# A change to a kernel

A Trainium2 kernel in Tile. Each change is traced through the code before it is run; then its result is given, and at the end why.

## The inputs

From the reference program:

~~~python
D_MODEL = 1024
BATCH = 1
SEQ = 256
DEPTH = 1
MIX_WIDTH = D_MODEL
HGRN_WIDTH = MIX_WIDTH // 2
HGRN_HEADS = 4
HGRN_HEAD_DIM = HGRN_WIDTH // HGRN_HEADS
HGRN_CHUNK = 64
POOL_WIDTH = MIX_WIDTH - HGRN_WIDTH
POOL_WINDOWS = (2, 4, 8, 16)
POOL_GROUP = POOL_WIDTH // len(POOL_WINDOWS)
IN_PROJ_WIDTH = 4 * HGRN_WIDTH + POOL_WIDTH
N_MEM = 256
XATTN_HEADS = 4
XATTN_HEAD_DIM = D_MODEL // XATTN_HEADS
N_EXPERTS = 32
TOP_K = 4
D_EXPERT = D_MODEL
SWIGLU_LIMIT = 7.0
SWIGLU_ALPHA = 1.702
MOE_BLOCK = 256
DEEPNORM_ALPHA = (2.0 * DEPTH) ** 0.25
DEEPNORM_BETA = (8.0 * DEPTH) ** -0.25
LN_EPS = 1e-5
RMS_EPS = 1e-6
kernel_name = "hgrn2_pool_memxattn_moe_deepnorm"
_drawn_inputs = setup_inputs
def setup_inputs(seed: int = 0) -> dict:
    key = jax.random.key(seed)
    ks = jax.random.split(key, 24)
    f32 = jnp.float32
    nrm = lambda k, shape, s: jax.random.normal(k, shape, f32) * s
    L, D, E, F = DEPTH, D_MODEL, N_EXPERTS, D_EXPERT
    return {
        "x": nrm(ks[0], (BATCH, SEQ, D), 1.0),
        "mem": nrm(ks[1], (BATCH, N_MEM, D), 1.0),
        "w_in": nrm(ks[2], (L, D, IN_PROJ_WIDTH), D ** -0.5),
        "lb_logits": nrm(ks[3], (L + 1, HGRN_WIDTH), 1.0),
        "hgrn_norm_w": 1.0 + nrm(ks[4], (L, HGRN_WIDTH), 0.02),
        "w_pool": nrm(ks[5], (L, len(POOL_WINDOWS), POOL_GROUP, POOL_GROUP), POOL_GROUP ** -0.5),
        "pool_scale": 1.0 + nrm(ks[6], (L, POOL_WIDTH), 0.1),
        "w_out": nrm(ks[7], (L, MIX_WIDTH, D), MIX_WIDTH ** -0.5 * DEEPNORM_BETA),
        "ln1_w": 1.0 + nrm(ks[8], (L, D), 0.02),
        "ln1_b": nrm(ks[9], (L, D), 0.02),
        "w_xq": nrm(ks[10], (L, D, D), D ** -0.5),
        "w_xk": nrm(ks[11], (L, D, D), D ** -0.5),
        "w_xv": nrm(ks[12], (L, D, D), D ** -0.5 * DEEPNORM_BETA),
        "w_xo": nrm(ks[13], (L, D, D), D ** -0.5 * DEEPNORM_BETA),
        "ln2_w": 1.0 + nrm(ks[14], (L, D), 0.02),
        "ln2_b": nrm(ks[15], (L, D), 0.02),
        "w_router": nrm(ks[16], (L, D, E), D ** -0.5),
        "b_router": nrm(ks[17], (L, E), 0.01),
        "w1": nrm(ks[18], (L, E, D, 2 * F), D ** -0.5),
        "b1": nrm(ks[19], (L, E, 2 * F), 0.02),
        "w2": nrm(ks[20], (L, E, F, D), F ** -0.5 * DEEPNORM_BETA),
        "b2": nrm(ks[21], (L, E, D), 0.02),
        "ln3_w": 1.0 + nrm(ks[22], (L, D), 0.02),
        "ln3_b": nrm(ks[23], (L, D), 0.02),
    }
def setup_inputs(seed=0):
    import zlib
    import numpy as np
    out = dict(_drawn_inputs(seed))
    spreads = {}
    factors = {'hgrn_norm_w': 3.66,
     'b_router': 3.906,
     'b1': 8.0,
     'b2': 6.47,
     'ln3_w': 2.827,
     'ln3_b': 2.91}
    for name, (base, spread) in spreads.items():
        noise = np.random.default_rng([zlib.crc32(name.encode()), seed]).standard_normal(out[name].shape)
        drawn = base * np.exp(spread * noise) if base else spread * noise
        out[name] = __import__('jax').numpy.asarray(drawn.astype(out[name].dtype))
    for name, factor in factors.items():
        out[name] = (out[name] * factor).astype(out[name].dtype)
    return out
~~~

## The kernel

This version passes the check below. Parts that the changes do not touch are left out, as marked.

~~~python
from contextlib import ExitStack
import concourse.bass as bass
import concourse.tile as tile
from concourse import mybir
from concourse._compat import with_exitstack
F32 = mybir.dt.float32
F32R = mybir.dt.float32r
BF16 = mybir.dt.bfloat16
I32 = mybir.dt.int32
U32 = mybir.dt.uint32
AF = mybir.ActivationFunctionType
ALU = mybir.AluOpType
AX = mybir.AxisListType
T, D, HD = 256, 1024, 128
NE, FE, CAP = 32, 1024, 64
XH = 4
ALPHA = 2.0 ** 0.25
# ... lines 18 to 89 stand in the diff
        return self
    def __call__(self, *args, **kwargs):
        return self
    def __getitem__(self, item):
        return self
    def __enter__(self):
        return self
# ... lines 97 to 107 stand in the diff
         b_router, w1, b1, w2, b2, ln3_w, ln3_b, out):
    nc = tc.nc
    V, S, G, PE = nc.vector, nc.scalar, nc.gpsimd, nc.tensor
    cst = ctx.enter_context(tc.tile_pool(name="cst", bufs=1))
    sm = ctx.enter_context(tc.tile_pool(name="sm", bufs=2))
    pe_pool = ctx.enter_context(tc.tile_pool(name="pick", bufs=1))
    pp = ctx.enter_context(tc.tile_pool(name="psum", bufs=8, space=bass.MemoryType.PSUM))
    count, box = [0], {"last_load": Blank()}
    def bank(shape=(128, 512)):
        count[0] += 1
        full = pp.tile([128, 512], F32, name=f"ps{count[0]}", tag="ps")
        if tuple(shape) == (128, 512):
            return full
        if len(shape) == 3:
            return full.rearrange("p (a b) -> p a b", a=shape[1])
        return full[: shape[0], : shape[1]]
    def dma(src):
        return lambda t: nc.sync.dma_start(out=t, in_=src)
    def wide(w, c0, c1, k0, k1):
        return w[0].rearrange("(k p) n -> p k n", p=128)[:, k0:k1, c0:c1]
    def last_w2(src):
        def go(t):
            box["last_load"] = nc.sync.dma_start(out=t, in_=src)
        return go
    def ln_src(w, b):
        def go(t):
            nc.sync.dma_start(out=t[:, 0, :], in_=w[0:1, :].to_broadcast([128, D]))
            nc.sync.dma_start(out=t[:, 1, :], in_=b[0:1, :].to_broadcast([128, D]))
        return go
    def halves(src):
        def go(t):
            n = t.shape[1] // 2
# ... lines 140 to 156 stand in the diff
            for n in range(4):
                r0 = row + 32 * (n % 2)
                nc.sync.dma_start(out=t[r0:r0 + 32, n // 2, :], in_=b1[0, :, 512 * n:512 * n + 512])
    def last_xv(src):
        def go(t):
            dma(src)(t)
            small_matrices()
        return go
    def last_f(src):
        def go(t):
            halves(src)(t)
            small_vectors()
        return go
    ring.load("x", [128, 2, D], halves(x[0].rearrange("(c p) d -> p c d", p=128)))
    ring.load("mem", [128, 2, D], dma(mem[0].rearrange("(c p) d -> p c d", p=128)))
    blocks = ("q", "f", "i", "g", "p", "xq0", "xq1")
    for b, name in enumerate(blocks[:5]):
        for j in range(2):
            src = wide(w_in, 512 * b, 512 * b + 512, 4 * j, 4 * j + 4)
            ring.load((name, j), [128, 4, 512], (dma if name != "f" else halves if j == 0 else last_f)(src))
    for name, w in (("xk", w_xk), ("xv", w_xv), ("out", w_out), ("xo", w_xo)):
        for j in range(4):
            src = wide(w, 0, D, 2 * j, 2 * j + 2)
            ring.load((name, j), [128, 2, D], last_xv(src) if (name, j) == ("xv", 3) else dma(src))
    for b in range(2):
        for j in range(2):
            ring.load((f"xq{b}", j), [128, 4, 512], dma(wide(w_xq, 512 * b, 512 * b + 512, 4 * j, 4 * j + 4)))
    ring.load("wpl", [128, 4, 128], dma(w_pool[0].rearrange("g c d -> c g d")))
# ... lines 185 to 197 stand in the diff
    xt = ring.take("x")
    ones = cst.tile([128, 128], BF16, name="ones")
    G.memset(ones, 1.0)
    mt_ = ring.get([128, 2048], I32)
    mf_ = mt_.bitcast(F32)
# ... lines 203 to 206 left out
    G.iota(idx, pattern=[[1, 128]], base=0, channel_multiplier=0)
    pidx = cst.tile([128, 1], I32, name="pidx")
    G.iota(pidx, pattern=[[0, 1]], base=0, channel_multiplier=1)
    full = mf_[:, 1664:1792]
    V.tensor_copy(out=full, in_=idx)
    fidx = cst.tile([128, CAP + 1], F32, name="fidx")
    V.tensor_copy(out=fidx, in_=full[:, :CAP + 1])
    fp = cst.tile([128, 1], F32, name="fp")
    V.tensor_copy(out=fp, in_=pidx)
    ident = cst.tile([128, 128], F32, name="ident")
    V.tensor_scalar(out=ident, in0=full, scalar1=fp, scalar2=None, op0=ALU.is_equal)
    one1 = ident[0:1, 0:1].to_broadcast([1, 128])
# ... lines 219 to 223 left out
        ps = bank((128, 128))
        for _ in range(n):
# ... lines 226 to 228 left out
    def level_mask(dst, l, src, cols, n):
        same, half = mt_[:, 768:768 + n], mt_[:, 1024:1024 + n]
# ... lines 231 to 246 left out
    class Operand:
        def __init__(self, parts, tiles=None):
            self.parts, self.tiles = parts, tiles or parts
        def __getitem__(self, item):
            return Operand([p[item] for p in self.parts])
        def put(self):
            ring.put(*self.tiles)
    class Halves:
        def __init__(self, shape):
            self.shape, self.half = shape, [None, None]
# ... lines 257 to 261 left out
        def put(self, *which):
            for b in which or (0, 1):
                self.half[b].put()
    class Features(Halves):
        def __init__(self):
            super().__init__([4, T])
# ... lines 268 to 276 left out
    def product(ps, lhs, rhs, start, stop):
        a, b = lhs.parts, rhs.parts
        PE.matmul(ps, a[0], b[0], start=start, stop=False)
        PE.matmul(ps, a[0], b[1], start=False, stop=False)
        PE.matmul(ps, a[1], b[0], start=False, stop=stop)
    def in_order(ins):
        return tc.keep_in_program_order(ins)
    def store(dst, ps, pin=False):
        i = S.copy(out=dst.parts[0], in_=ps)
        if pin:
            in_order(i)
        i = V.tensor_tensor(out=dst.parts[1], in0=ps, in1=dst.parts[0].bitcast(F32), op=ALU.subtract)
        if pin:
            in_order(i)
    ready = {}
    follows = {}
    for seq in (["f", "q"], ["i", "g", "p", "xk", "xv"], ["out", "xq0", "xq1", "xo"]):
        keys = [(name, j) for name in seq for j in range(2 if name in blocks else 4)]
        for a, b in zip(keys, keys[1:]):
            follows[a] = b
    def prepare(key, pin=False):
        if key is None or key in ready:
# ... lines 299 to 305 stand in the diff
            if pin:
# ... lines 307 to 313 stand in the diff
        return ready[key]
    def projection(name, src, groups, consume, feature, phases=1):
        nt = 2 if name in blocks else 4
        kp = 8 // nt
        n = len({g[0] for g in groups})
        for ph in range(phases):
            mine = [g for g in groups if g[0] * phases // n == ph]
            ps = {}
            for j in range(nt):
                w = weight((name, j))
                for b, *_ in mine:
# ... lines 325 to 329 left out
                for i, ((b, first, last, place, cols, toks), q) in enumerate(steps):
                    k = kp * j + q
                    lhs, rhs = (w[:, q, cols], src[:, k, toks]) if feature else (src[:, k, toks], w[:, q, cols])
                    product(place(ps[b]), lhs, rhs, k == 0 and first, k == 7 and last)
                    if i % kp == kp - 1:
                        yield kp * (0.32 if feature else 0.64)
# ... lines 336 to 344 left out
    def token_major(name, src, consume, phases=1):
        nn = 1 if name in blocks else 2
# ... lines 347 to 350 left out
        for _ in gen:
            pass
    side, finished = [], set()
    def fill(us):
        while us > 0 and side:
            try:
                us -= next(side[0][1])
            except StopIteration:
                finished.add(side.pop(0)[0])
    def finish(name):
        while name not in finished:
            fill(0.01)
    def transposed(src, dst, c, pin=False):
        for j in range(2):
            ps = bank((128, 4, 128))
            for k in range(4):
                PE.transpose(ps[:, k, :], src[:, c, 128 * (4 * j + k):128 * (4 * j + k) + 128], ident)
            store(dst[:, 4 * j:4 * j + 4, 128 * c:128 * c + 128], ps, pin)
            yield 0.4
    xT = Features()
    warm(26)
    run(transposed(xt, xT, 0, True))
    rest = transposed(xt, xT, 1, True)
# ... lines 374 to 378 left out
    with tc.issue_after(box["split"].ins):
        constants()
    vecT = cst.tile([128, 32], F32, name="vecT")
    lb = cst.tile([128, 4], F32, name="lb")
# ... lines 383 to 389 stand in the diff
        V.tensor_tensor(out=lmx, in0=vecT[:, 0:4], in1=vecT[:, 4:8], op=ALU.max)
        for r in range(2):
            V.tensor_tensor(out=le[:, r, :], in0=vecT[:, 4 * r:4 * r + 4], in1=lmx, op=ALU.subtract)
        S.activation(out=le, in_=le, func=AF.Exp)
# ... lines 394 to 398 left out
    kq = ring.get([128, 2, 4, T])
    ks, qp = kq[:, 0], kq[:, 1]
    raw = ring.get([128, 2, 4, T])
# ... lines 402 to 414 left out
        S.copy(out=qr[:, 2 * a:2 * a + 2, :], in_=z)
# ... lines 416 to 422 left out
    gate = fb[:, 1].rearrange("p (c v) -> p c v", c=2)
# ... lines 424 to 428 left out
    def values():
        yield from token_major("i", xT, lambda c, n, ps: S.copy(out=val[:, c, :], in_=ps))
# ... lines 431 to 496 left out
        ps = bank((128, 4, 128))
# ... lines 498 to 506 left out
        ps = bank((128, 4, 128))
# ... lines 508 to 524 left out
        ps = small_scores(a, ks, qr)
# ... lines 526 to 556 left out
    ps = bank((128, 4, 128))
    for h in range(4):
        PE.matmul(ps[:, h, :], ks[:, h, 0:128], qp[:, h, 128:256], start=True, stop=True)
    S.copy(out=sxT, in_=ps)
# ... lines 561 to 566 left out
        ps = bank((128, 4, 128))
# ... lines 568 to 579 left out
    for c, (ps, rr) in enumerate(ops):
# ... lines 581 to 586 left out
        ps = bank((128, 4, 128))
# ... lines 588 to 596 left out
    fill(9)
    ring.put(mt_, kq, sc, fb, sx)
    def add_residual(dst, src, c, n, ps, st):
        nn = slice(512 * n, 512 * n + 512)
# ... lines 601 to 612 left out
        in_order(V.scalar_tensor_tensor(out=dst, in0=src, scalar=mean, in1=w, op0=ALU.subtract, op1=ALU.mult))
        V.scalar_tensor_tensor(out=dst, in0=dst, scalar=rd, in1=b, op0=ALU.mult, op1=ALU.add)
    def center(r, c, st):
        mean, rd = scale_of(st)
# ... lines 617 to 625 stand in the diff
            else:
                in_order(S.activation(out=dst[:, q, :], in_=ps[:, q, :], func=AF.Identity, scale=w, bias=b))
    def sublayer(name, src, res, norm, flip, early=None, gap=None, first=None):
        st = [sm.tile([128, 2, 6], F32, name="st") for _ in range(2)]
# ... lines 630 to 634 left out
        ps = [[bank(), bank()], [bank(), bank()]]
        for j in range(2):
# ... lines 637 to 640 left out
            ready.pop((name, j)).put()
            if first:
                first(j)
        src.put(0)
# ... lines 645 to 689 left out
        S.copy(out=b1s, in_=raw)
# ... lines 691 to 696 left out
        ps = bank((128, 2, 256))
# ... lines 698 to 712 left out
    def attend_out(c, a):
        pt = bank((128, 4, 128))
# ... lines 715 to 719 left out
        ps = bank((128, 2, 256))
# ... lines 721 to 761 left out
        ps = bank((128, NE))
        in_order(PE.matmul(ps, one1, brow, start=True, stop=False))
# ... lines 764 to 768 left out
        in_order(V.max(out=mx, in_=ps))
        mi = sm.tile([128, 8], U32, name="mi")
        in_order(V.max_index(out=mi, in_max=mx, in_values=ps))
        oh = pe_pool.tile([128, 4, NE], F32, name="oh", tag="pT", bufs=2)
        in_order(V.tensor_tensor(out=oh, in0=fidx[:, :NE].unsqueeze(1).to_broadcast([128, 4, NE]),
                                 in1=mi[:, 0:4].unsqueeze(2).to_broadcast([128, 4, NE]), op=ALU.is_equal))
        with nc.allow_low_precision(reason="sums of one 1 at most"):
# ... lines 776 to 782 left out
        in_order(V.scalar_tensor_tensor(out=rm[:, c, :], in0=rk, scalar=1.0, in1=selb[:, c, :], op0=ALU.add,
                                        op1=ALU.mult))
# ... lines 785 to 795 left out
    def b2_src(t):
        for row, half, src in ((0, 0, b2[0]), (NE, 0, ln2_b), (64, 0, ln2_w), (96, 0, ln3_w), (96, 1, ln3_b)):
            nc.sync.dma_start(out=t[row:row + src.shape[0], half, :], in_=src)
    ring.load("b2", [128, 2, D], b2_src)
    def bias(ps, n, bias_of, start=True):
        in_order(PE.matmul(ps, bias_of(n), b1s[:, n // 2], start=start, stop=False))
    def biased(bias_of):
        ps = [bank() for _ in range(4)]
# ... lines 804 to 806 left out
    def selector(parts):
        sel = pe_pool.tile([128, 2, 2, CAP], F32R, name="sel", tag="sel")
        a, b = [p.unsqueeze(3).to_broadcast([128, 2, 2, CAP]) for p in parts]
        in_order(V.tensor_tensor(out=sel, in0=a, in1=b, op=ALU.add))
        return lambda n: sel[:, n % 2].rearrange("p s m -> p (s m)")
    def static_bias(i):
        rows = ident.rearrange("p (r q e) -> p r q e", r=2, q=2)
        return selector([rows[:, r, :, 2 * i:2 * i + 2] for r in range(2)])
    def flip_z(c):
        if c == 0:
            box["x2T"] = ring.get([128, 8, T])
        x2T = box["x2T"]
# ... lines 819 to 825 stand in the diff
        warm(16)
        lg.append(logits(0))
    sublayer("xo", oT, xt, center, flip_z, early=first_logits, gap=lambda: choose(0, lg[0]),
             first=later_heads)
    z2 = xt
    warm(24)
    def overflow():
        cps = bank((128, NE))
        for c in range(2):
            in_order(PE.matmul(cps, ones, selb[:, c, :], start=c == 0, stop=c == 1))
        cmax = cst.tile([128, 1], F32, name="cmax")
        in_order(V.reduce_max(out=cmax, in_=cps, axis=AX.X))
        in_order(V.tensor_scalar(out=cmax, in0=cmax, scalar1=float(CAP), scalar2=float(NP), op0=ALU.is_gt, op1=ALU.mult))
        trips = cst.tile([128, 1], I32, name="trips")
        in_order(V.tensor_copy(out=trips, in_=cmax))
        return trips
    def add_to_sum(yacc, scratch):
        b2t = box["b2t"] = ring.take("b2")
# ... lines 844 to 847 left out
        ps = bank((NE, 256))
        for c in range(2):
            in_order(PE.transpose(ps[:, 128 * c:128 * c + 128], gsel[:, c, :], ident))
        in_order(S.copy(out=gT[0:NE], in_=ps.rearrange("p (c t) -> p c t", c=2)))
# ... lines 852 to 861 left out
    def last_vectors():
        b2t = box["b2t"]
        box["wb3"] = wb3 = ring.get([128, 2, D])
        for j in range(2):
            for n in range(2):
# ... lines 867 to 869 left out
                in_order(S.copy(out=wb3[:, j, nn], in_=ps))
        ring.put(b2t)
    xg = pe_pool.tile([128, 8, 128], F32, name="xg", tag="xg")
    def slots():
        return pe_pool.tile([128, 2, 2, CAP], F32, name="p1", tag="p1")
    def place(p1, c, rcol, base):
        return in_order(V.tensor_tensor(out=p1[:, c], in0=base.unsqueeze(1).to_broadcast([128, 2, CAP]),
                        in1=rcol.unsqueeze(2).to_broadcast([128, 2, CAP]), op=ALU.is_equal))
    def weigh(p1, gcol):
        ps = bank((128, 264))
        for c in range(2):
            in_order(PE.transpose(ps[:, 128 * c:128 * c + 128], p1[:, c].rearrange("p e s -> p (e s)"), ident))
        for c in range(2):
            in_order(PE.matmul(ps[:, 256:258], p1[:, c].rearrange("p e s -> p (e s)"), gcol[:, c, :], start=c == 0, stop=c == 1))
        pT = pe_pool.tile([128, 256], F32R, name="pT", tag="pT", bufs=2)
        gate = pe_pool.tile([128, 1], F32, name="gate", tag="gate", bufs=2)
        in_order(S.copy(out=pT, in_=ps[:, 0:256]))
        for s in range(2):
            in_order(S.copy(out=gate[CAP * s:CAP * s + CAP, :], in_=ps[CAP * s:CAP * s + CAP, 256 + s:257 + s]))
        return pT, gate
    def gather(ps, p1, c, banks=(0, 1)):
# ... lines 891 to 897 stand in the diff
                scaled(xg[:, 4 * j:4 * j + 4, :], ps[j], 4 * j, j == 1)
    def placed(rcol, base):
        p1 = slots()
        for c in range(2):
            place(p1, c, rcol[:, c, :], base)
        return p1
    def gathered(p1):
# ... lines 905 to 913 stand in the diff
                aside()
            for n in range(4):
# ... lines 916 to 922 stand in the diff
        halves = [slice(512 * n, 512 * n + 512) for n in range(2)]
        for n, nn in enumerate(halves):
            in_order(V.tensor_scalar(out=hb[:, 0, nn], in0=ps[n], scalar1=LIMIT, scalar2=None, op0=ALU.min))
            in_order(V.tensor_scalar(out=hb[:, 1, nn], in0=ps[2 + n], scalar1=LIMIT, scalar2=-LIMIT, op0=ALU.min, op1=ALU.max))
        yield
        for nn in halves:
            in_order(V.scalar_tensor_tensor(out=hb[:, 1, nn], in0=hb[:, 1, nn], scalar=1.0, in1=hb[:, 0, nn],
                                   op0=ALU.add, op1=ALU.mult))
# ... lines 931 to 963 stand in the diff
        yacc = box["yacc"]
        ps = bank((128, nn.stop - nn.start))
        for r in range(2):
            in_order(PE.matmul(ps, pT[:, 128 * c:128 * c + 128], yt[:, r, nn], start=r == 0, stop=r == 1))
        if first:
            in_order(V.tensor_copy(out=yacc[:, c, nn], in_=ps))
            return
        in_order(V.tensor_tensor(out=yacc[:, c, nn], in0=yacc[:, c, nn], in1=ps, op=ALU.add))
    def combine_all(pT, first=False):
        for c in range(2):
            for n in range(2):
                combine(pT, c, slice(512 * n, 512 * n + 512), first)
    def static_cols(i):
        return rm[:, :, 2 * i:2 * i + 2]
# ... lines 978 to 988 stand in the diff
    p1 = slots()
    gps = [bank((128, 4, 128)) for _ in range(2)]
    place(p1, 0, static_cols(0)[:, 0, :], slot1)
    choose(1, lg[1])
    gather(gps, p1, 0, (0,))
    rank(1)
    gather(gps, p1, 0, (1,))
    hps = [bank() for _ in range(4)]
    sel = static_bias(0)
    last_place = place(p1, 1, static_cols(0)[:, 1, :], slot1)
    gather(gps, p1, 1)
    with tc.issue_after(last_place.ins):
        for c in range(2):
            gates_of(c)
    hb, picked = [None, None], {}
    trips = overflow()
    def first_aside():
        picked[0] = static_weigh(0, p1)
        box["p1"] = placed(static_cols(1), slot1)
# ... lines 1008 to 1021 stand in the diff
        if n == 1:
            flip_activations(hb[0])
        activate = swiglu(hps, hb[n % 2])
# ... lines 1025 to 1035 stand in the diff
            combine_all(picked.pop(n - 1)[0], n == 1)
        if n == 8:
            add_to_sum(yacc, hb[n % 2][:, 1])
        if n == 10:
            last_vectors()
        if n < NP - 1:
            picked[n + 1] = static_weigh(n + 1, p1)
            biased_banks = biased(sel)
        if n == 0:
            run(activate)
    wb3, (pT, gate), hb2 = box["wb3"], picked[NP - 1], hb[(NP - 1) % 2]
    hb = hb[0]
    st = [cst.tile([128, 3, 6], F32, name=f"st{c}") for c in range(2)]
    def settle(col, n):
        for c in range(2):
            combine(pT, c, slice(col, col + n))
            in_order(V.bn_stats(out=st[c][:, {0: 0, 512: 1, 896: 2}[col], :], in_=yacc[:, c, col:col + n]))
    waiting = None
    for col, n, k0, m in LAST:
        if k0 == 0:
# ... lines 1056 to 1063 stand in the diff
            weighted(ps, gate, slice(col, col + n))
            waiting = (col, n)
    settle(*waiting)
    fin = ring.get([128, 2, D])
    def final_norm():
# ... lines 1069 to 1072 left out
        in_order(V.tensor_scalar(out=rs[:, 0, :], in0=mv[:, :, 1], scalar1=LN_EPS, scalar2=None, op0=ALU.add))
        pow_half(rs[:, 1, :], rs[:, 0, :], 2)
        scale = [(mv[:, c, 0:1], rs[:, 1, c:c + 1]) for c in range(2)]
        for c, n in ((0, 0), (0, 1), (1, 0), (1, 1)):
            nn = slice(512 * n, 512 * n + 512)
# ... lines 1078 to 1080 left out
    with tc.issue_after(box["last_load"].ins):
        n_trips = nc.values_load(trips[0:1, 0:1], min_val=0, max_val=NP)
    cnt_e = cst.tile([128, 2], F32, name="cnt_e")
    V.tensor_copy(out=cnt_e, in_=fidx[:, 0:2])
    with tc.For_i(0, n_trips, 1) as it:
        work = ring.get([128, 2048])
# ... lines 1087 to 1090 left out
        low, tmp, base = work[:, 72:73], work[:, 96:128], work[:, 128:128 + CAP]
# ... lines 1092 to 1098 left out
                for h in range(2):
                    V.tensor_scalar(out=low, in0=cnt_e[:, s:s + 1], scalar1=float(NE * (2 * h + q)), scalar2=None, op0=ALU.add)
                    V.tensor_tensor(out=bsel[:, h, q, s:s + 1], in0=low, in1=fp, op=ALU.is_equal)
        for r in range(1, T // CAP):
            V.tensor_scalar(out=base, in0=slot1, scalar1=float(CAP * r), scalar2=None, op0=ALU.add)
# ... lines 1104 to 1124 stand in the diff
        for c in range(2):
            for j, (lo, hi) in enumerate(((0, 512), (512, 896), (896, D))):
                V.bn_stats(out=st[c][:, j, :], in_=yacc[:, c, lo:hi])
        final_norm()
_INS = ["x", "mem", "w_in", "lb_logits", "hgrn_norm_w", "w_pool", "pool_scale", "w_out", "ln1_w", "ln1_b", "w_xq",
        "w_xk", "w_xv", "w_xo", "ln2_w", "ln2_b", "w_router", "b_router", "w1", "b1", "w2", "b2", "ln3_w", "ln3_b"]
_OUTS = [((1, 256, 1024), "float32")]
def kernel(**inputs):
    import numpy as _np
    import concourse.bacc as _bacc
    import concourse.tile as _tile
# ... lines 1136 to 1138 left out
    arrays, args = {}, []
    for name in _INS:
        a = _np.ascontiguousarray(inputs[name])
        arrays[f"in_{name}_dram"] = a
        args.append(nc.dram_tensor(f"in_{name}_dram", a.shape, _mybir.dt.from_np(a.dtype), kind="ExternalInput").ap())
    for i, (shape, dtype) in enumerate(_OUTS):
        dt = _mybir.dt.from_np(_np.dtype(dtype))
        args.append(nc.dram_tensor(f"out_{i}_dram", shape, dt, kind="ExternalOutput").ap())
# ... lines 1147 to 1150 left out
~~~

## The check

Each version is built for the chip and then run in the instruction-level simulator with its race detector on. The run must end, and the outputs must be finite and agree with the reference within bounds. A version can fail by a data race, a semaphore race, a deadlock, NaN or inf, wrong values, a read of memory that it has not written, or a refusal by the build. The simulator fills memory that was never written with NaN and refuses most reads of bytes that still belong to an earlier tile. Tile gives a tile its slot at its first write; tiles of one tag take their slots in the order in which the code first writes them, while other ready work may be reordered; a deadlock over slots is found when the kernel is built.

## Change 1, to the kernel above

~~~diff
--- before.py
+++ after.py
@@ -18,72 +18,160 @@
 LN_EPS, RMS_EPS = 1e-5, 1e-6
 LIMIT, SW_ALPHA = 7.0, 1.702
 WINDOWS = (2, 4, 8, 16)
-SLOTS = 24
-W2_ROWS = (2, 4)
+BUFFERS, SINGLES = 11, 2
+HALF = 2048
+Q1, Q2 = 2, 4
 LAST = ((0, 512, 0, 4), (0, 512, 4, 2), (0, 512, 6, 2), (512, 384, 0, 4), (512, 384, 4, 2), (512, 384, 6, 2),
         (896, 128, 0, 4), (896, 128, 4, 4))
+class Slots:
+    def __init__(self):
+        self.free = [f"b{i}" for i in range(BUFFERS)]
+        self.single = [f"s{i}" for i in range(SINGLES)]
+        self.open = {}
+    def copy(self):
+        new = Slots()
+        new.free, new.single = list(self.free), list(self.single)
+        new.open = {k: (kind, list(used)) for k, (kind, used) in self.open.items()}
+        return new
+    def alloc(self, units, kind):
+        if units == 1:
+            for tag, (k, used) in self.open.items():
+                if k == kind and not all(used):
+                    half = used.index(False)
+                    used[half] = True
+                    return tag, half
+            if self.single:
+                return self.single.pop(0), None
+        if not self.free:
+            return None
+        tag = self.free.pop(0)
+        if units == 2:
+            return tag, None
+        self.open[tag] = (kind, [True, False])
+        return tag, 0
+    def release(self, place):
+        tag, half = place
+        if half is None:
+            (self.single if tag[0] == "s" else self.free).append(tag)
+            return
+        used = self.open[tag][1]
+        used[half] = False
+        if not any(used):
+            del self.open[tag]
+            self.free.append(tag)
 class Ring:
-    def __init__(self, make, n, schedule=None):
-        self.make, self.n, self.schedule = make, n, schedule
-        self.free = [f"r{i}" for i in range(n)]
+    def __init__(self, make, schedule=None, tc=None):
+        self.make, self.schedule, self.tc = make, schedule, tc
+        self.last = {}
+        self.slots, self.base = Slots(), {}
         self.held, self.queue, self.done = {}, {}, {}
-        self.time, self.made, self.issued = 0, 0, 0
-        self.begin, self.end, self.wanted = {}, {}, []
-    def _tick(self):
-        if self.schedule is not None:
-            while self.issued < len(self.schedule) and self.schedule[self.issued][0] <= self.time:
-                key = self.schedule[self.issued][1]
-                shape, src = self.queue.pop(key)
-                t = self._slot(shape)
-                src(t)
-                self.done[key] = t
-                self.issued += 1
+        self.time, self.issued = 0, 0
+        self.events, self.tiles = [], []
+    def _tick(self, event):
+        if self.schedule is None:
+            self.events.append(event)
+            return
+        while self.issued < len(self.schedule) and self.schedule[self.issued][0] <= self.time:
+            key = self.schedule[self.issued][1]
+            shape, src = self.queue.pop(key)
+            t = self._tile(shape, F32)
+            self._behind(self.held[id(t)][1], lambda: src(t))
+            self.done[key] = t
+            self.issued += 1
         self.time += 1
-        return self.time - 1
-    def _slot(self, shape, dtype=F32):
-        self.made += 1
-        if self.schedule is None:
-            return self.make(shape, dtype, None, None)
-        tag = self.free.pop(0)
-        t = self.make(shape, dtype, f"ring{self.made}", tag)
-        self.held[id(t)] = (t, tag)
+    def _traced(self):
+        return self.tc.nc.cur_bb.bb.instructions
+    def _behind(self, place, load):
+        n = len(self._traced())
+        load()
+        before = self.last.get(place[0])
+        if before is not None:
+            for ins in self._traced()[n:]:
+                self.tc.add_manual_dep(ins, before, mybir.DependencyInfo(mybir.DependencyClass.NoSync,
+                                       mybir.DependencyReason.DATA), reason="buffer order")
+    @staticmethod
+    def units(shape):
+        n = 1
+        for m in shape[1:]:
+            n *= m
+        return -(-n // HALF)
+    def _tile(self, shape, dtype):
+        place = self.slots.alloc(self.units(shape), dtype == F32R)
+        tag, half = place
+        if not half:
+            n = HALF if tag[0] == "s" else 2 * HALF
+            self.base[tag] = self.make([128, n], F32R if dtype == F32R else F32, tag)
+        n = 1
+        for m in shape[1:]:
+            n *= m
+        t = self.base[tag][:, HALF * (half or 0):HALF * (half or 0) + n]
+        if dtype == I32:
+            t = t.bitcast(I32)
+        if len(shape) > 2:
+            names = "abcd"[:len(shape) - 1]
+            t = t.rearrange(f"p ({' '.join(names)}) -> p {' '.join(names)}", **dict(zip(names[1:], shape[2:])))
+        self.held[id(t)] = (t, place)
+        return t
+    def _note(self, t):
+        self.tiles.append(t)
         return t
     def get(self, shape, dtype=F32, fill=None):
-        now = self._tick()
-        t = self._slot(shape, dtype)
-        if fill and self.schedule is not None:
+        if self.schedule is None:
+            t = self._note(Blank())
+            self._tick(("get", id(t), self.units(shape), dtype == F32R))
+            return t
+        self._tick(None)
+        t = self._note(self._tile(shape, dtype))
+        if fill:
             fill(t)
-        self.begin[id(t)] = (now, t)
         return t
     def put(self, *tiles):
         for t in tiles:
-            self.end[id(t)] = self._tick()
+            self._tick(("put", id(t)))
             if self.schedule is not None:
-                self.free.append(self.held.pop(id(t))[1])
+                place = self.held.pop(id(t))[1]
+                self.slots.release(place)
+                self.last[place[0]] = self._traced()[-1].name
     def load(self, key, shape, src):
         self.queue[key] = (shape, src)
     def take(self, key):
-        now = self._tick()
-        if self.schedule is not None:
-            return self.done.pop(key)
-        self.queue.pop(key)
-        t = self._slot(None)
-        self.wanted.append((now, key, t))
-        return t
+        if self.schedule is None:
+            t = self._note(Blank())
+            self._tick(("take", id(t), self.units(self.queue.pop(key)[0]), key))
+            return t
+        self._tick(None)
+        return self._note(self.done.pop(key))
     def plan(self):
         assert not self.queue, self.queue
-        used = [0] * (self.time + 1)
-        for now, t in list(self.begin.values()) + [(n, t) for n, _, t in self.wanted]:
-            for i in range(now, self.end.get(id(t), self.time) + 1):
-                used[i] += 1
-        assert max(used) <= self.n, max(used)
-        out, last = [], 0
-        for now, key, _ in self.wanted:
-            while now > last and used[now - 1] < self.n:
-                now -= 1
-                used[now] += 1
-            out.append((now, key))
-            last = now
+        events = self.events
+        takes = [(i, e) for i, e in enumerate(events) if e[0] == "take"]
+        def goes(slots, place, i, end):
+            slots, place = slots.copy(), dict(place)
+            for e in events[i:end]:
+                if e[0] == "get":
+                    place[e[1]] = slots.alloc(e[2], e[3])
+                    if place[e[1]] is None:
+                        return False
+                elif e[0] == "put":
+                    slots.release(place.pop(e[1]))
+            return True
+        slots, place, out, n = Slots(), {}, [], 0
+        for i, e in enumerate(events):
+            while n < len(takes) and (i == 0 or events[i - 1][0] == "put" or takes[n][0] == i):
+                end, load = takes[n]
+                trial = slots.copy()
+                at = trial.alloc(load[2], False)
+                if at is None or not goes(trial, {**place, load[1]: at}, i, end):
+                    assert end > i, (load, slots.free, slots.open)
+                    break
+                slots, place[load[1]] = trial, at
+                out.append((i, load[3]))
+                n += 1
+            if e[0] == "get":
+                place[e[1]] = slots.alloc(e[2], e[3])
+                assert place[e[1]], e
+            elif e[0] == "put":
+                slots.release(place.pop(e[1]))
         return out
 class Blank:
     def __getattr__(self, name):
@@ -97,11 +185,14 @@
     def __exit__(self, *exc):
         return False
 def decoder_layer(tc, *args):
-    dry = Ring(lambda *a: Blank(), SLOTS)
+    dry = Ring(None)
     emit(Blank(), dry, *[Blank() for _ in args])
     with tc.tile_pool(name="ring", bufs=1) as rp:
-        ring = Ring(lambda shape, dtype, name, tag: rp.tile(shape, dtype, name=name, tag=tag), SLOTS, dry.plan())
-        emit(tc, ring, *args)
+        count = [0]
+        def make(shape, dtype, tag):
+            count[0] += 1
+            return rp.tile(shape, dtype, name=f"ring{count[0]}", tag=tag)
+        emit(tc, Ring(make, dry.plan(), tc), *args)
 @with_exitstack
 def emit(ctx: ExitStack, tc: tile.TileContext, ring, x, mem, w_in, lb_logits, hgrn_norm_w, w_pool,
          pool_scale, w_out, ln1_w, ln1_b, w_xq, w_xk, w_xv, w_xo, ln2_w, ln2_b, w_router,
@@ -140,17 +231,20 @@
             for j in range(2):
                 nc.sync.dma_start(out=t[:, n * j:n * j + n], in_=src[:, n * j:n * j + n])
         return go
-    vec = pe_pool.tile([32, 128], F32, name="vec", tag="p1")
+    vec = pe_pool.tile([16, 128], F32, name="vec", tag="p1")
+    vec2 = pe_pool.tile([8, 256], F32, name="vec2", tag="sel")
     def small_vectors():
         row = 0
-        for v, n in ((lb_logits, 8), (hgrn_norm_w, 4), (pool_scale, 4), (ln2_w, 8), (ln2_b, 8)):
+        for v, n in ((lb_logits, 8), (hgrn_norm_w, 4), (pool_scale, 4)):
             nc.sync.dma_start(out=vec[row:row + n, :], in_=v.rearrange("r (h p) -> (r h) p", p=128))
             row += n
+        for row, v in ((0, ln2_w), (4, ln2_b)):
+            nc.sync.dma_start(out=vec2[row:row + 4, :], in_=v.rearrange("r (h x) -> (r h) x", x=256))
     wr = pe_pool.tile([128, 8, NE], F32, name="wr", tag="xg")
     brow = cst.tile([1, NE], F32, name="brow")
     b1s = cst.tile([128, 2, 512], F32R, name="b1s")
     def small_matrices():
-        nc.sync.dma_start(out=wr, in_=w_router[0].rearrange("(k p) e -> p k e", p=128))
+        nc.sync.dma_start(out=wr.rearrange("p (k q) e -> p k (q e)", q=Q1), in_=w_router[0].rearrange("(k p q) e -> p k (q e)", p=128, q=Q1))
         nc.sync.dma_start(out=brow, in_=b_router)
     def b1_src(t):
         for row in range(0, 128, 64):
@@ -185,13 +279,25 @@
     ring.load("ln1", [128, 2, D], ln_src(ln1_w, ln1_b))
     ring.load("b1", [128, 2, 512], b1_src)
     NP = NE // 2
+    def w1_src(e, k):
+        return w1[0, e, 256 * k:256 * k + 256, :].rearrange("(p q) n -> p q n", q=Q1)
+    def both(i, k):
+        def go(t):
+            for s in range(2):
+                nc.sync.dma_start(out=t[:, s, :], in_=w1_src(2 * i + s, k // Q1)[:, k % Q1, :])
+        return go
+    def whole(src):
+        return lambda t: nc.sync.dma_start(out=t, in_=src)
+    for k in range(8):
+        ring.load(("w1", 0, k), [128, 2, 2 * FE], both(0, k))
     for e in range(NE):
-        for k in range(8):
-            ring.load(("w1", e // 2, k, e % 2), [128, 2 * FE], dma(w1[0, e, 128 * k:128 * k + 128, :]))
-        down_src = w2[0, e].rearrange("(j p r) n -> p j r n", p=128, r=W2_ROWS[e // 2 == NP - 1])
+        if e > 1:
+            for k in range(8 // Q1):
+                ring.load(("w1", e // 2, k, e % 2), [128, 2 * Q1 * FE], whole(w1_src(e, k).rearrange("p q n -> p (q n)")))
+        down_src = w2[0, e].rearrange("(j p r) n -> p j r n", p=128, r=Q2)
         if e // 2 < NP - 1:
-            for j in range(4):
-                ring.load(("w2", e // 2, j, e % 2), [128, 2, D], dma(down_src[:, j]))
+            for j in range(8 // Q2):
+                ring.load(("w2", e // 2, j, e % 2), [128, Q2 * D], whole(down_src[:, j].rearrange("p r n -> p (r n)")))
         else:
             for c0, n, k, m in LAST:
                 ring.load(("w2l", c0, k, e % 2), [128, m, n], last_w2(down_src[:, k // 4, k % 4:k % 4 + m, c0:c0 + n]))
@@ -299,7 +405,8 @@
             return
         t = ring.take(key)
         shape = [128, 4, 512] if key[0] in blocks else [128, 2, D]
-        hi, lo = ring.get(shape, F32R), ring.get(shape, F32R)
+        parts = ring.get([128, 2] + shape[1:], F32R)
+        hi, lo = parts[:, 0], parts[:, 1]
         for k in range(shape[1]):
             i = S.copy(out=hi[:, k], in_=t[:, k])
             j = V.tensor_tensor(out=lo[:, k], in0=t[:, k], in1=hi[:, k].bitcast(F32), op=ALU.subtract)
@@ -307,7 +414,7 @@
                 in_order(i)
                 box["split"] = in_order(j)
         ring.put(t)
-        ready[key] = Operand([hi, lo])
+        ready[key] = Operand([hi, lo], [parts])
     def weight(key):
         prepare(key)
         prepare(follows.get(key))
@@ -383,7 +490,9 @@
     om = cst.tile([128, 4], F32, name="om")
     def lower_bound():
         vps = bank((128, 32))
-        in_order(PE.transpose(vps, vec, ident[:32, :32]))
+        in_order(PE.transpose(vps[:, 0:16], vec, ident[:16, :16]))
+        for q in range(Q1):
+            in_order(PE.transpose(vps[:, 16 + 8 * q:24 + 8 * q], vec2[:, q::Q1], ident[:8, :8]))
         V.tensor_copy(out=vecT, in_=vps)
         lmx = sm.tile([128, 4], F32, name="lmx")
         le = sm.tile([128, 2, 4], F32, name="le")
@@ -617,9 +726,13 @@
         for n in range(2):
             nn = slice(512 * n, 512 * n + 512)
             V.tensor_scalar(out=r[:, c, nn], in0=r[:, c, nn], scalar1=mean, scalar2=rd, op0=ALU.subtract, op1=ALU.mult)
+    def features(k):
+        first = 128 * Q1 * (k // Q1) + k % Q1
+        return slice(first, first + 127 * Q1 + 1, Q1)
     def scaled(dst, ps, k, vector):
         for q in range(4):
-            w, b = vecT[:, 16 + k + q:17 + k + q], vecT[:, 24 + k + q:25 + k + q]
+            col = 16 + 8 * (q % Q1) + (k + q) // Q1
+            w, b = vecT[:, col:col + 1], vecT[:, col + 4:col + 5]
             if vector:
                 in_order(V.tensor_scalar(out=dst[:, q, :], in0=ps[:, q, :], scalar1=w, scalar2=b, op0=ALU.mult,
                                          op1=ALU.add))
@@ -819,7 +932,7 @@
         for j in range(2):
             ps = bank((128, 4, 128))
             for k in range(4):
-                in_order(PE.transpose(ps[:, k, :], xt[:, c, 128 * (4 * j + k):128 * (4 * j + k) + 128], ident))
+                in_order(PE.transpose(ps[:, k, :], xt[:, c, features(4 * j + k)], ident))
             scaled(x2T[:, 4 * j:4 * j + 4, 128 * c:128 * c + 128], ps, 4 * j, c == 1 and j == 1)
     lg = []
     def first_logits():
@@ -891,7 +1004,7 @@
         for j in banks:
             for k in range(4):
                 kk = 4 * j + k
-                in_order(PE.matmul(ps[j][:, k, :], z2[:, c, 128 * kk:128 * kk + 128],
+                in_order(PE.matmul(ps[j][:, k, :], z2[:, c, features(kk)],
                                    p1[:, c].rearrange("p e s -> p (e s)"),
                                    start=c == 0 and k == 0, stop=c == 1 and k == 3))
             if c == 1:
@@ -905,9 +1018,8 @@
         ps = [bank((128, 4, 128)) for _ in range(2)]
         for c in range(2):
             gather(ps, p1, c)
-    def up(ps, w1t, release, late=None, aside=None):
-        for k in range(8):
-            wt = [w1t(k, s) for s in range(2)]
+    def up(ps, w1t, late=None, aside=None):
+        for k, (wt, used) in enumerate(w1t):
             if k == 2 and late:
                 for n in range(4):
                     bias(ps[n], n, late, False)
@@ -916,7 +1028,7 @@
                 for s in range(2):
                     in_order(PE.matmul(ps[n][CAP * s:CAP * s + CAP, :], xg[:, k, CAP * s:CAP * s + CAP],
                               wt[s][:, 512 * n:512 * n + 512], start=k == 0 and late is not None, stop=k == 7))
-            release(wt)
+            ring.put(*used)
     def activations(hb):
         return hb[:, 0].rearrange("p (k s) -> p k s", k=8)
     def swiglu(ps, hb):
@@ -931,33 +1043,31 @@
             in_order(S.activation(out=hb[:, 0, nn], in_=hb[:, 0, nn], func=AF.Sigmoid, scale=SW_ALPHA))
         for nn in halves:
             in_order(V.tensor_tensor(out=hb[:, 1, nn], in0=hb[:, 1, nn], in1=hb[:, 0, nn], op=ALU.mult))
-    def flip_activations(hb, rows=W2_ROWS[0]):
+    def flip_activations(hb):
         aT = activations(hb)
         for j in range(2):
             pt = bank((128, 4, 128))
             for k in range(4):
                 kk = 4 * j + k
-                r0 = 128 * (kk - kk % rows) + kk % rows
-                in_order(PE.transpose(pt[:, k, :], hb[:, 1, r0:r0 + 127 * rows + 1:rows], ident))
+                r0 = 128 * (kk - kk % Q2) + kk % Q2
+                in_order(PE.transpose(pt[:, k, :], hb[:, 1, r0:r0 + 127 * Q2 + 1:Q2], ident))
             in_order(S.copy(out=aT[:, 4 * j:4 * j + 4, :], in_=pt))
-    def down_step(ps, aT, wt, q, k, nn):
+    def down_step(ps, aT, wt, k, nn):
         for s in range(2):
-            in_order(PE.matmul(ps[CAP * s:CAP * s + CAP, :], aT[:, k, CAP * s:CAP * s + CAP], wt[s][:, q, nn],
+            in_order(PE.matmul(ps[CAP * s:CAP * s + CAP, :], aT[:, k, CAP * s:CAP * s + CAP], wt[s][:, nn],
                       start=k == 0, stop=k == 7))
     def weighted(ps, gate, nn):
         n = nn.stop - nn.start
         in_order(S.activation(out=yt[:, 0, nn], in_=ps[:, :n], func=AF.Copy, scale=gate))
         in_order(V.scalar_tensor_tensor(out=yt[:, 1, nn], in0=ps[:, :n], scalar=gate, in1=yt[:, 0, nn].bitcast(F32), op0=ALU.mult,
                                         op1=ALU.subtract))
-    def down(hb, w2t, release, gate):
+    def down(hb, w2t, gate):
         aT = activations(hb)
         ps = [bank() for _ in range(2)]
-        for j in range(4):
-            wt = [w2t(j, s) for s in range(2)]
-            for q in range(2):
-                for n in range(2):
-                    down_step(ps[n], aT, wt, q, 2 * j + q, slice(512 * n, 512 * n + 512))
-            release(wt)
+        for k, (wt, used) in enumerate(w2t):
+            for n in range(2):
+                down_step(ps[n], aT, wt, k, slice(512 * n, 512 * n + 512))
+            ring.put(*used)
         for n in range(2):
             weighted(ps[n], gate, slice(512 * n, 512 * n + 512))
     def combine(pT, c, nn, first=False):
@@ -978,11 +1088,21 @@
     def static_weigh(i, p1):
         return weigh(p1, gsel[:, :, 2 * i:2 * i + 2])
     def take_w1(i):
-        return lambda k, s: ring.take(("w1", i, k, s))
+        for k in range(8):
+            if i == 0:
+                t = ring.take(("w1", 0, k))
+                yield [t[:, s] for s in range(2)], [t]
+                continue
+            if k % Q1 == 0:
+                pair = [ring.take(("w1", i, k // Q1, s)) for s in range(2)]
+            at = 2 * FE * (k % Q1)
+            yield [t[:, at:at + 2 * FE] for t in pair], pair if k % Q1 == Q1 - 1 else []
     def take_w2(i):
-        return lambda j, s: ring.take(("w2", i, j, s))
-    def release(wt):
-        ring.put(*wt)
+        for k in range(8):
+            if k % Q2 == 0:
+                pair = [ring.take(("w2", i, k // Q2, s)) for s in range(2)]
+            at = D * (k % Q2)
+            yield [t[:, at:at + D] for t in pair], pair if k % Q2 == Q2 - 1 else []
     rank(0)
     lg.append(logits(1))
     ring.put(box["x2T"])
@@ -1008,14 +1128,14 @@
         box["sel"] = static_bias(1)
     for n in range(NP):
         if n == 0:
-            up(hps, take_w1(0), release, sel, first_aside)
+            up(hps, take_w1(0), sel, first_aside)
             p1, sel = box["p1"], box["sel"]
             yt = ring.get([128, 2, D], F32R)
         else:
             if n < NP - 1:
                 p1 = placed(static_cols(n + 1), slot1)
                 sel = static_bias(n + 1)
-            up(biased_banks, take_w1(n), release)
+            up(biased_banks, take_w1(n))
             hps = biased_banks
         if n < 2:
             hb[n] = ring.get([128, 2, FE])
@@ -1025,11 +1145,11 @@
         next(activate)
         if n > 0:
             run(activate)
-            down(hb[(n - 1) % 2], take_w2(n - 1), release, picked[n - 1][1])
+            down(hb[(n - 1) % 2], take_w2(n - 1), picked[n - 1][1])
         if n < NP - 1:
             gathered(p1)
         if n > 0:
-            flip_activations(hb[n % 2], W2_ROWS[n == NP - 1])
+            flip_activations(hb[n % 2])
         if n == 1:
             box["yacc"] = yacc = ring.get([128, 2, D])
         if n > 0:
@@ -1056,8 +1176,8 @@
             ps = bank()
         wt = [ring.take(("w2l", col, k0, s)) for s in range(2)]
         for q in range(m):
-            down_step(ps[:, :n], activations(hb2), wt, q, k0 + q, slice(0, n))
-        release(wt)
+            down_step(ps[:, :n], activations(hb2), [t[:, q] for t in wt], k0 + q, slice(0, n))
+        ring.put(*wt)
         if waiting and k0 == 0:
             settle(*waiting)
         if k0 + m == 8:
@@ -1104,21 +1224,31 @@
             p1 = placed(rc, base)
             gathered(p1)
             pT, gate = weigh(p1, gc)
-            def load1(k, s):
-                def fill(t):
-                    src = w1[0].rearrange("(i s) d n -> i s d n", s=2)[bass.ds(it, 1), s, 128 * k:128 * k + 128, :]
-                    nc.sync.dma_start(out=t, in_=src.rearrange("o p n -> p (o n)"))
-                return ring.get([128, 2 * FE], fill=fill)
-            def load2(j, s):
-                def fill(t):
-                    src = w2[0].rearrange("(i s) d n -> i s d n", s=2)[bass.ds(it, 1), s, 256 * j:256 * j + 256, :]
-                    nc.sync.dma_start(out=t, in_=src.rearrange("o (p r) n -> p (o r) n", r=2))
-                return ring.get([128, 2, D], fill=fill)
+            def load1():
+                for k in range(8):
+                    wt = []
+                    for s in range(2):
+                        def fill(t):
+                            src = w1[0].rearrange("(i s) d n -> i s d n", s=2)[bass.ds(it, 1), s]
+                            src = src[:, 256 * (k // Q1):256 * (k // Q1) + 256, :].rearrange("o (p q) n -> p (o q) n", q=Q1)
+                            nc.sync.dma_start(out=t, in_=src[:, k % Q1, :])
+                        wt.append(ring.get([128, 2 * FE], fill=fill))
+                    yield wt, wt
+            def load2():
+                for k in range(8):
+                    wt = []
+                    for s in range(2):
+                        def fill(t):
+                            src = w2[0].rearrange("(i s) d n -> i s d n", s=2)[bass.ds(it, 1), s]
+                            src = src[:, 512 * (k // Q2):512 * (k // Q2) + 512, :].rearrange("o (p r) n -> p (o r) n", r=Q2)
+                            nc.sync.dma_start(out=t, in_=src[:, k % Q2, :])
+                        wt.append(ring.get([128, D], fill=fill))
+                    yield wt, wt
             hps = biased(selector([bsel[:, h] for h in range(2)]))
-            up(hps, load1, release)
+            up(hps, load1())
             run(swiglu(hps, hb))
             flip_activations(hb)
-            down(hb, load2, release, gate)
+            down(hb, load2(), gate)
             combine_all(pT)
         V.tensor_scalar(out=cnt_e, in0=cnt_e, scalar1=2.0, scalar2=None, op0=ALU.add)
         ring.put(work)
~~~

### Trace

1. Hunks in order.
- Constants: `BUFFERS, SINGLES = 11, 2`, `HALF = 2048`, `Q1, Q2 = 2, 4`. `Slots` hands out whole buffers, halves or singles. `Ring` cuts views from `self.base[tag]`, adds NoSync edges in `_behind`, and has a new `plan`.
- `decoder_layer`: `make` allocates by tag.
- `vec` shrinks to [16,128]. New `vec2` [8,256], tag "sel". The `wr` load is permuted.
- w1 and w2 loads: 2 and 4 rows a partition, larger tiles.
- `prepare`: one F32R tile `parts`.
- `lower_bound`: one transpose becomes three, in bank `vps`.
- `features`, `scaled`, `flip_z`, `gather`: strided feature columns.
- `up`, `down`, `flip_activations`, `take_w1`, `take_w2`, `load1`, `load2`: generators, one row order.

2. Space. The new ring is 11 × 16384 + 2 × 8192 = 196608 bytes a partition. The old one was 24 × 8192 = 196608. `vec2` needs 1024 bytes, and `sel` [128,2,2,64] F32R is already 1024 under that tag. Totals are equal.

3. Units. x [128,2,1024] is 2048 elements, 1 unit. `parts` is 4096, 2 units, as many as hi and lo took before. The tile ("w1",0,k) is 4096, and the later static w1 tiles and the w2 tiles before the "w2l" pieces are 4096. Single-unit tiles take an open half first, then s0 and s1, then open a b buffer. Fragmentation is caught only by the asserts in `plan`; the event list cannot be formed because many gets are in lines left out.

4. Do the dry run and the real run stay in step? In the dry run each get, put and take appends one event. In the real run each advances `time` once, and loads with schedule time ≤ `time` are issued first. In `plan`, loads at index i allocate before event i. `put` ticks, then releases, as in `plan`. The two runs allocate in the same sequence. Keys use `id(t)`, and `_note` keeps the tiles alive.

5. How does `_tile` treat halves?
`if not half: ... self.base[tag] = self.make(...)`
This fires for `None` and also for `half == 0`. When a buffer is first opened, `alloc` returns `(tag, 0)` and a new base is right. But `alloc` also returns half 0 from an open buffer: `half = used.index(False)` gives 0 for `used == [False, True]`. That state arises when half 0 is released and half 1 is still held, since `release` deletes the entry only `if not any(used)`.

6. What follows from that state? `make` creates a new tile under the same tag in a pool with `bufs=1`. The old tile still backs the live half-1 view. The new tile gets its slot only after every reader of the old tile has run. If a reader of the old half 1 depends on the new tile, or queues behind its first write, the build finds a slot deadlock. A later half 1 goes into the new base, which stays consistent. So the failure mode is a cycle, not stale data.

7. Does the state occur? Run the opening by hand. The takes start with x, then ("f",0), then ("f",1). At i = 0 the `while` loop prefetches in take order as long as `goes` holds.
- x gets s0. The second take gets s1.
- The third opens b0 half 0, the fourth fills b0 half 1, and so on in pairs.
- Loads are issued only at i = 0, after a put, or when due.

Raw weights are released in order by `ring.put(t)` in `prepare`. For a pair in one buffer, half 0 is put first and the state is `[False, True]`. The next index has `events[i - 1][0] == "put"`, so `plan` tries the next load. All attention-phase loads have 1 unit and kind False. `alloc` scans `self.open` first and returns that freed half 0. With the ring kept full by greedy prefetch, this is the ordinary case and repeats along about 30 weight loads.

8. Follow such a case. Base A holds weight W0 (half 0, consumed) and W1 (half 1, loaded, not yet split). The new load Wn makes base B under the same tag. Its DMA is B's first write and waits for the release of A, that is for the `S.copy` and `V.tensor_tensor` that read W1.
- Do these depend on Wn? W1 is taken before Wn, because loads are issued in take order. Its DMA was traced earlier.
- Its split writes `parts`, a whole buffer from the free list, whose earlier tile has all its readers traced earlier.
- No edge runs from Wn back to the readers of W1, so this case only delays Wn.

Step 6 therefore needs a half 1 with a reader that depends on the new tile or queues behind its first write.

9. Long-lived single-unit F32 tiles include `mt_` (I32, kind False), `kq`, `raw`, `sc`, `fb`, `sx`, later `hb`, `yacc`, `wb3`, `fin`, `work`. A `get` of one unit also takes any open half. Take `mt_`, fetched right after x. It sits in whichever half or single is left after the i = 0 prefetch, which `goes` checks only up to each load's own take. It lives until `ring.put(mt_, kq, sc, fb, sx)`. If such a tile holds half 1 and the half-0 neighbour is a weight that gets released, the next load takes half 0 under a new base. That load waits for the last reader of the long tile, and the last reader comes after projections that need this weight: a cycle. The same can hold for `hb[n]` or `yacc` in half 1 with a later single-unit get or load ("b2", `wb3`, "w2l" pieces, `fin`) in half 0. For example, `yacc` is read in `final_norm` after the "w2l" products. The exact placement depends on lines left out.

10. Is the mirrored case safe? A long tile in half 0 with half 1 reused keeps the same base, and Tile orders accesses from the tile's history. However, two consecutive gets may fill half 0 and half 1 of one buffer. When half 0 of such a pair is put first, the fault of step 9 arises. `raw` in half 1 probably ends first. For `hb[0]`, `yt` (F32R, own kind), `hb[1]` and `yacc`, halves are never released. In the dynamic loop, `load1` tiles come in pairs and are put together, so both halves free before the next get; put ticks issue no loads there.

11. Index check of the permutation. Chunk k holds features 256(k//2) + 2p + k%2. `w1_src` uses "(p q)" on 256 rows, `take_w1` offsets by k%2, and `wr` uses "(k p q)", which agree. `vec2[:, q::2]` transposed gives column 16 + 8q + row, with rows 0–3 the weight blocks and rows 4–7 the bias. `scaled` uses q%2, equal to (k+q)%2 since k is 0 or 4. For k+q = 5 the column is 16 + 8 + 2 = 26 and the bias column is 30, as required. w2 chunk kk is 512(kk//4) + 4p + kk%4, and `r0` for kk = 5 is 513. Values match.

12. `vec2` under tag "sel" is read in `lower_bound`, long before the first `selector`. The three transposes write disjoint columns of one bank and accumulate nothing. The Trainium skill, PSUM page, states that such packed transposes keep their data because only bits are cleared.

13. Weighing. The index changes are consistent and the space is unchanged. The riskiest line is `if not half`, which rebuilds a base under a live half 1. The state is reached often (step 7), is harmless for in-order weights (step 8), and closes a cycle when a remaining reader of half 1 depends on the new tile or queues behind its first write (steps 6 and 9). With mixed lifetimes over many allocations, one such pairing is likely, though not shown on printed lines. The forecast is a slot deadlock found at build, ahead of a `plan` assert.

Verdict before the run: it deadlocks (chance of passing: 30 in 100).

### Result

The version deadlocked.

~~~text
DeadlockException: Deadlock detected!
Tile ring36_1278 (needed by I-1281, InstTensorScalarPtr from kernel.py::564) is waiting for a slot of tag 'b2' of pool 'ring' (bufs=1); all of that tag's slots are held by ring21_592.
Tile ring40_1424 (needed by I-1425, InstTensorCopy from kernel.py::391) is waiting for a slot of tag 'b5' of pool 'ring' (bufs=1); all of that tag's slots are held by ring28_962.
Tile ring44_1494 (needed by I-1495, InstTensorCopy from kernel.py::411) is waiting for a slot of tag 'b10' of pool 'ring' (bufs=1); all of that tag's slots are held by ring41_1429.
Tile ring42_1462 (needed by I-1463, InstDMACopy from kernel.py::216) is waiting for a slot of tag 'b6' of pool 'ring' (bufs=1); all of that tag's slots are held by ring32_1119.
If the tiles on a line above must be live at the same time, raise bufs= for their tag or give some of them another tag.
  line 1277, in kernel: with _tile.TileContext(nc) as tc:
~~~

## Trying a fix

Steps 5, 6 and 9 of the trace already name this fault. In the message ring36 waits for tag 'b2' behind ring21, beside waits on 'b5', 'b10' and 'b6'; likely some only follow from another. The repair must keep the base while its buffer is open.

~~~diff
--- before.py
+++ after.py
@@ -97,7 +97,8 @@
         return -(-n // HALF)
     def _tile(self, shape, dtype):
+        shared = set(self.slots.open)
         place = self.slots.alloc(self.units(shape), dtype == F32R)
         tag, half = place
-        if not half:
+        if tag not in shared:
             n = HALF if tag[0] == "s" else 2 * HALF
             self.base[tag] = self.make([128, n], F32R if dtype == F32R else F32, tag)
~~~

A base is now made only when its whole buffer was free, so every access to the earlier base is already traced and slot waits point backwards. A reused half waits only for its own earlier accesses. Allocation and `plan` do not change, nor does the space of 196608 bytes. The remaining risks are a fault that the deadlock hid, chiefly in the permuted rows or the dynamic loop, and the NoSync edges of `_behind` beside true dependencies. Passing is likelier than not. Chance of passing: 77 in 100.

The patched version passed the check.

The run confirms the repair with the `_behind` edges kept, though the patched version was not run on a chip. The patch cures the fault for the check and gives up no part of the change; no other printed line makes a base. "A reused half waits only for its own earlier accesses" is false: `self.last[place[0]]` keeps the last instruction traced before the `put`, whatever it accesses, so a load can also be ordered behind an instruction that does not touch its half.

## Why change 1 failed

The rule that decides the case is in the message: tiles that must be live at the same time cannot share a tag with `bufs=1`. A new base under a tag with one half still held is such a case where a remaining access to the held half depends on the new tile or is ordered behind its first write; otherwise, as in step 8, the new tile only waits. Keeping one tile until both halves are released avoids the case. Which of the four tags closes the cycle is not named.

Before the change `_slot` popped a whole tag for each tile and `put` gave it back, so no tag served two held tiles and no view outlived its tile's turn.

On a chip. The build stops while the instructions are being ordered, so no program exists and nothing reaches a chip.

The trace in hindsight. Steps 5 and 6 decided it. The count in step 7, "about 30 weight loads", holds: the printed loads give 10 + 16 + 4 = 30, or 31 with "wpl". In step 9 the sizes of `sc`, `fb` and `sx`, and the placements, rest on left-out lines, and the step stressed loads as victims; the message shows three of four waiting tiles needed by compute instructions, one by a DMA. Step 10 guessed that `raw` ends first. The result settles step 3: no `plan` assert fired. The `_behind` edges of step 1 were never traced; each orders a load behind an instruction traced before it, and the patched version, which keeps them, builds and passes.

To carry over. Where an allocator returns `None` for "whole" and 0 or 1 for a half, check every truth test such as `if not half` against index 0, and where a new tile under a `bufs=1` tag is made while a view of the earlier tile is still held, check that no remaining access to that view depends on the new tile or is ordered behind its first write.
